# A change to a kernel

A Trainium2 kernel in Tile. Each change is traced through the code before it is run; then its result is given, and at the end why.

## The inputs

From the reference program:

~~~python
D_MODEL = 1024
BATCH = 1
SEQ = 1024
DEPTH = 1
MLSTM_HEADS = 4
MLSTM_WIDTH = D_MODEL
MLSTM_HEAD_DIM = MLSTM_WIDTH // MLSTM_HEADS
MLSTM_CHUNK = 128
CONV_WIDTH = 4
S5_WIDTH = D_MODEL // 2
S5_GROUP = 16
S5_GROUPS = S5_WIDTH // S5_GROUP
S5_STATE = 64
DT_MIN = 0.001
DT_MAX = 0.1
N_BRANCHES = 2
NORM_EPS = 1e-6
IN_TOTAL = 3 * MLSTM_WIDTH + 2 * MLSTM_HEADS + 2 * S5_WIDTH + N_BRANCHES * D_MODEL
kernel_name = "hybrid_mlstm_s5_gated_block"
_first_inputs = setup_inputs
_narrow_inputs = setup_inputs
~~~

The reference program's inputs, by name, type and shape:

~~~text
x: float32 [1, 1024, 1024]
norm_pre_g: float32 [1, 1024]
w_in: float32 [1, 1024, 6152]
conv_w: float32 [1, 4, 1024]
conv_b: float32 [1, 1024]
w_q: float32 [1, 4, 256, 256]
w_k: float32 [1, 4, 256, 256]
w_v: float32 [1, 4, 256, 256]
b_i: float32 [1, 4]
b_f: float32 [1, 4]
head_g: float32 [1, 1024]
skip_a: float32 [1, 1024]
w_a_out: float32 [1, 1024, 1024]
lam_re: float32 [1, 32, 64]
lam_im: float32 [1, 32, 64]
log_dt: float32 [1, 32]
B_re: float32 [1, 32, 64, 16]
B_im: float32 [1, 32, 64, 16]
C_re: float32 [1, 32, 16, 64]
C_im: float32 [1, 32, 16, 64]
D_skip: float32 [1, 32, 16]
w_glu: float32 [1, 512, 512]
b_glu: float32 [1, 512]
w_b_out: float32 [1, 512, 1024]
w_o: float32 [1, 1024, 1024]
norm_post_g: float32 [1, 1024]
~~~

## The kernel

This version passes the check below. Parts that the changes do not touch are left out, as marked.

~~~python
import math
from collections import deque
from contextlib import ExitStack
import concourse.bass as bass
import concourse.tile as tile
from concourse import mybir
from concourse._compat import with_exitstack
from concourse.masks import make_identity
F32 = mybir.dt.float32
F32R = mybir.dt.float32r
I32 = mybir.dt.int32
AF = mybir.ActivationFunctionType
ALU = mybir.AluOpType
PSUM = bass.MemoryType.PSUM
P = 128
L = 1024
D = 1024
KT = D // P
H = 4
DH = 256
NCH = 8
G = 32
GP = 16
NS = 64
NG = 16
TS = 8
DV = DH + 2
EPS = 1e-6
NEG = -1.0e30
OFF_U, OFF_Z, OFF_O, OFF_IF, OFF_UB, OFF_ZB, OFF_G = 0, 1024, 2048, 3072, 3080, 3592, 4104
@with_exitstack
def hybrid_block(ctx, tc, x, norm_pre_g, w_in, conv_w, conv_b, w_q, w_k, w_v, b_i, b_f, head_g,
# ... lines 33 to 36 left out
    V, A, PE, PL, SY = nc.vector, nc.scalar, nc.tensor, nc.gpsimd, nc.sync
    def sbpool(name, bufs=1):
        return tc.tile_pool(name=name, bufs=bufs, reuse_waits="tile")
    main = ctx.enter_context(sbpool("main"))
    wp = ctx.enter_context(sbpool("wp", 2))
    ps = ctx.enter_context(tc.tile_pool(name="ps", bufs=1, space=PSUM))
    def bank():
        return ps.tile([P, 512], F32, tag="pp", bufs=3, name="pp")
    def mbank():
        return ps.tile([P, 512], F32, tag="pm", bufs=5, name="pm")
    dscr = ctx.enter_context(tc.tile_pool(name="dscr", bufs=1, space=bass.MemoryType.DRAM))
    t1_d = dscr.tile([D, L], F32, name="t1_d")
    t2_d = dscr.tile([D, L], F32, name="t2_d")
    zb_d = dscr.tile([512, L], F32, name="zb_d")
    yg_d = dscr.tile([512, L], F32, name="yg_d")
    gb_d = dscr.tile([D, L], F32, name="gb_d")
    pa_d = dscr.tile([D, L], F32, name="pa_d")
    yh_d = dscr.tile([768, L], F32, name="yh_d")
    yl_d = dscr.tile([768, L], F32, name="yl_d")
    cs_d = dscr.tile([D, L], F32, name="cs_d")
    sz_d = dscr.tile([D, L], F32, name="sz_d")
    so_d = dscr.tile([L, D], F32, name="so_d")
    int_d = dscr.tile([32, P], F32, name="int_d")
    nm_d = dscr.tile([32, P], F32, name="nm_d")
    ident = main.tile([P, P], F32, name="ident")
    make_identity(nc, ident)
    halfm = main.tile([P, 8], F32, name="halfm")
    PL.memset(halfm, -0.5)
    pending = deque()
    def store(dst, src):
        pending.append(lambda: SY.dma_start(dst, src))
    stage2 = []
    def defer(f, n=1):
        stage2.append([n, f])
    def step2():
        old = list(stage2)
        stage2.clear()
        for n, f in old:
            if n > 1:
                stage2.append([n - 1, f])
            else:
                f()
    def flush2():
        while stage2:
            step2()
    def tick():
        while pending:
            pending.popleft()()
    xh = [main.tile([P, L], F32R, tag=f"xh{k}", name=f"xh{k}") for k in range(KT)]
    xl = [main.tile([P, L], F32R, tag=f"xl{k}", name=f"xl{k}") for k in range(KT)]
    def dma_w(parts, kt, ncol):
        step = max(1, 1056 // ncol)
        raws = []
        for k0 in range(0, kt, step):
            n = min(step, kt - k0)
            raw = wp.tile([P, n, ncol], F32, tag="wr", name="wr")
# ... lines 93 to 100 left out
    def split_w(kt, ncol, raws):
        wh = wp.tile([P, kt, ncol], F32R, tag="wh", name="wh")
        wl = wp.tile([P, kt, ncol], F32R, tag="wl", name="wl")
        for k0, n, raw in raws:
            A.activation(wh[:, k0:k0 + n, :], raw, AF.Copy)
            V.tensor_tensor(wl[:, k0:k0 + n, :], raw, wh[:, k0:k0 + n, :].bitcast(F32),
                            op=ALU.subtract)
        return wh, wl
# ... lines 109 to 111 left out
    ready = deque()
    def plan(key, parts, kt, ncol):
        order.append((key, parts, kt, ncol))
    def fetch():
        if order and not raw_q:
            key, parts, kt, ncol = order.popleft()
            raw_q.append((key, kt, ncol, dma_w(parts, kt, ncol)))
    def pump():
        if not ready:
            fetch()
            if raw_q:
                key, kt, ncol, raws = raw_q.popleft()
                ready.append((key, split_w(kt, ncol, raws)))
        pending.append(fetch)
    def take(key, ahead=True):
        pump()
        k, w = ready.popleft()
        assert k == key, (k, key)
        if ahead:
            pump()
        return w
    def win_piece(off, n=256):
        return [w0[:, off:off + n]]
    def dot3(o, lh, ll, rh, rl, k, first, last):
        PE.matmul(o, lh, rh, start=first, stop=False)
        PE.matmul(o, lh, rl, start=False, stop=False)
        PE.matmul(o, ll, rh, start=False, stop=last)
    def proj_cm(o, w, mcol, rh, rl, sl, ks=None, first=True, last=True):
        wh, wl = w
        ks = list(range(len(rh))) if ks is None else ks
        for i, k in enumerate(ks):
            dot3(o, wh[:, i, mcol:mcol + P], wl[:, i, mcol:mcol + P], rh[k][:, sl], rl[k][:, sl], k,
                 first and i == 0, last and i == len(ks) - 1)
    def proj_tm(o, lhs_h, lhs_l, w, c0, n, nk):
        wh, wl = w
        for k in range(nk):
            dot3(o, lhs_h(k), lhs_l(k), wh[:, k, c0:c0 + n], wl[:, k, c0:c0 + n], k, k == 0,
                 k == nk - 1)
    HS = [slice(0, 512), slice(512, 1024)]
    fillers = deque()
    def run(u):
        tick()
        pre, body = u
        if pre:
            pre()
        if fillers and fillers[0][0]:
            fillers[0][0]()
            fillers[0] = (None,) + fillers[0][1:]
        new = len(stage2)
        body()
        fresh = stage2[new:]
        del stage2[new:]
        step2()
        stage2.extend(fresh)
    def fill(n=1):
        for _ in range(n):
            if fillers:
                run(fillers.popleft())
    def unit(body, pre=None):
        return (pre, body)
    for i in range(1):
        plan(("g", i), win_piece(OFF_G + 256 * i), KT, 256)
    for i in range(2):
        plan(("ub", i), win_piece(OFF_UB + 256 * i), KT, 256)
    for i in range(1, 8):
        plan(("g", i), win_piece(OFF_G + 256 * i), KT, 256)
    for i in range(2):
        plan(("zb", i), win_piece(OFF_ZB + 256 * i), KT, 256)
    plan("glu", [w_glu[0]], 4, 512)
    for i in range(2):
        plan(("yb", i), [w_b_out[0][:, 512 * i:512 * i + 512]], 4, 512)
    for h in range(H):
        if h == 0:
            plan(("o", 0), [w0[:, OFF_O:OFF_O + 256], w0[:, OFF_IF:OFF_IF + 8]], KT, 264)
        else:
            plan(("z", h), win_piece(OFF_Z + DH * h), KT, 256)
            plan(("o", h), win_piece(OFF_O + DH * h), KT, 256)
        if h == 0:
            plan(("z", h), win_piece(OFF_Z + DH * h), KT, 256)
        plan(("u", h), win_piece(OFF_U + DH * h), KT, 256)
        plan(("qkv", h), [w_q[0, h], w_k[0, h], w_v[0, h]], 2, 768)
    for i in range(4):
        plan(("ya", i), [w_a_out[0][0:768, 256 * i:256 * i + 256]], 6, 256)
    plan("ya3", [w_a_out[0][768:1024, :]], 2, 1024)
    for i in range(4):
        plan(("wo", i), [w_o[0][:, 256 * i:256 * i + 256]], KT, 256)
    pa = ExitStack()
    gp_ = pa.enter_context(sbpool("gp", 3))
    prep = ExitStack()
    xp = prep.enter_context(sbpool("xp", 8))
    ssx = xp.tile([P, NCH], F32, tag="ssx", bufs=1, name="ssx")
    def load_x(t):
        xt = xp.tile([P, D], F32, tag="xt", name="xt")
        SY.dma_start(xt, x[0, t * P:(t + 1) * P, :])
        return xt
    def norm_x(t, xt):
        s = ssx[:, t:t + 1]
        jk = xp.tile([P, D], F32, tag="junk", bufs=2, name="junk")
        A.activation(jk, xt, AF.Square, accum_out=s)
        PL.tensor_scalar(s, s, 1.0 / D, EPS, op0=ALU.mult, op1=ALU.add)
        PL.tensor_tensor(s, s, halfm[:, 0:1], op=ALU.pow)
        V.tensor_scalar(xt, xt, s, None, op0=ALU.mult)
    def evac_x(hf, k, pt):
        A.activation(xh[k][:, HS[hf]], pt, AF.Copy, scale=gpre[:, k:k + 1])
        V.scalar_tensor_tensor(xl[k][:, HS[hf]], pt, gpre[:, k:k + 1],
                               xh[k][:, HS[hf]].bitcast(F32), op0=ALU.mult, op1=ALU.subtract)
    def trans_x(hf, k, xts):
        pt = mbank()
        for t in range(4):
            PE.transpose(pt[:, t * P:(t + 1) * P], xts[t][:, k * P:(k + 1) * P], ident)
        evac_x(hf, k, pt)
    def spill_tanh(o, dst):
        t = gp_.tile([P, 512], F32, tag="tg", bufs=3, name="tg")
        A.activation(t, o, AF.Tanh, scale=0.5)
        store(dst, t)
    cur = {}
    def g_unit(i, m, hf):
        if m == 0 and hf == 0:
            cur["g"] = take(("g", i))
        o = bank()
        proj_cm(o, cur["g"], m * P, xh, xl, HS[hf])
        ct = 2 * i + m
        dst = (t1_d if ct < 8 else t2_d)[(ct % 8) * P:(ct % 8 + 1) * P, HS[hf]]
        spill_tanh(o, dst)
    def zb_unit(i, m, hf):
        if m == 0 and hf == 0:
            cur["zb"] = take(("zb", i))
        o = bank()
        proj_cm(o, cur["zb"], m * P, xh, xl, HS[hf])
        t = gp_.tile([P, 512], F32, tag="tg", bufs=3, name="tg")
        A.activation(t, o, AF.Tanh, scale=0.5)
        V.scalar_tensor_tensor(t, t, 1.0, o, op0=ALU.add, op1=ALU.mult)
        ct = 2 * i + m
        store(zb_d[ct * P:(ct + 1) * P, HS[hf]], t)
    xts = [load_x(t) for t in range(4)]
    NPAR = 68
    prow = xp.tile([NPAR, P], F32, tag="prow", bufs=1, name="prow")
# ... lines 249 to 257 left out
    par = main.tile([P, NPAR], F32, name="par")
# ... lines 259 to 276 left out
    V.tensor_scalar(bgl, bgl, 0.5, None, op0=ALU.mult)
# ... lines 278 to 291 left out
    def b4k(name, shape, bufs=1, tag=None):
        return sp.tile(list(shape), F32, tag=tag or name, bufs=bufs, name=name)
    def ub_unit(pc, j):
        if j == 0:
            cur["ub"] = take(("ub", pc))
            for q in range(2):
                u0s[2 * pc + q] = b4k("u0", (P, 8, TS, NG), 4)
        o = bank()
        proj_tm(o[:, :256], lambda k: xh[k][:, j::TS], lambda k: xl[k][:, j::TS], cur["ub"], 0, 256,
                KT)
        for q in range(2):
            A.copy(u0s[2 * pc + q][:, :, j, :],
                   o[:, q * P:(q + 1) * P].rearrange("p (g m) -> p g m", m=NG))
    def ut_half(b, hb):
        if hb == 0:
            ut[b] = b4k("ut", (P, 8, P), 4)
        pt = mbank()
        for g in range(4):
            PE.transpose(pt[:, g * P:(g + 1) * P],
                         u0s[b][:, 4 * hb + g].rearrange("p j m -> p (j m)"), ident)
        A.copy(ut[b][:, 4 * hb:4 * hb + 4].rearrange("p g c -> p (g c)"), pt)
    ub_steps = deque((pc, j) for pc in range(2) for j in range(TS))
    def ubstep():
        if ub_steps:
            pc, j = ub_steps.popleft()
            run(unit(lambda: ub_unit(pc, j)))
            if pc and j % 2:
                ut_half(j // 4, j // 2 % 2)
    def small(name, shape=(P, GP)):
        return sp.tile(list(shape), F32, name=name, tag=name)
    prm = sp.tile([GP, 3, P], F32, name="prm", tag="w_i")
# ... lines 323 to 332 left out
    craw = sp.tile([P, 2, 2, P], F32, name="craw", tag="w_r")
# ... lines 334 to 344 left out
    pt = mbank()
# ... lines 346 to 350 left out
    pt = mbank()
# ... lines 352 to 359 left out
    ubstep()
    def tt(o, a, b, op):
        V.tensor_tensor(o, a, b, op=op)
    def mul(o, a, b):
        tt(o, a, b, ALU.mult)
# ... lines 365 to 373 left out
        V.tensor_scalar(w_, k_, 127.0, magic, op0=ALU.add, op1=ALU.add)
        V.tensor_scalar(w_.bitcast(I32), w_.bitcast(I32), 23, None, op0=ALU.logical_shift_left)
# ... lines 376 to 403 left out
    A.activation(hs, rr, AF.Sin, scale=0.5)
# ... lines 405 to 444 left out
    def bc(a, shape):
        return a.to_broadcast(shape)
    ubstep()
    cmul(pw_r[:, :, 2], pw_i[:, :, 2], a_r, a_i, a_r, a_i)
    for lo, n in ((2, 2), (4, 4)):
# ... lines 450 to 487 left out
        for hf in range(2):
# ... lines 489 to 491 left out
        for hf in range(2):
# ... lines 493 to 501 left out
        sh = [P, 4, TS, NG]
# ... lines 503 to 507 left out
        sh = [P, 4, 9, NG]
# ... lines 509 to 531 left out
    def s5_w(b):
        q = st[b]
        wt = b4k("wt", (P, 2, 4, P))
        for ri, w in enumerate(q["w"]):
            pt = mbank()
            for g in range(4):
                PE.transpose(pt[:, g * P:(g + 1) * P], w[:, g].rearrange("p s m -> p (s m)"), ident)
            A.copy(wt[:, ri].rearrange("p g c -> p (g c)"), pt)
        q["wt"] = wt
# ... lines 541 to 578 left out
        V.tensor_tensor_scan(zr, rf, zr, 0.0, op0=ALU.mult, op1=ALU.add)
        V.tensor_tensor_scan(zi, rf, zi, 0.0, op0=ALU.mult, op1=ALU.add)
# ... lines 581 to 614 left out
    def s5_out(b):
        ysb = st[b]["y"]
        yg = b4k("yg", (P, L), 4, "u0")
        for th_ in range(2):
            pt = mbank()
            for t in range(4):
                PE.transpose(pt[:, t * P:(t + 1) * P],
                             ysb[:, 4 * th_ + t].rearrange("p g n -> p (g n)"), ident)
            A.activation(yg.rearrange("p (c t) -> p t c", t=TS)[:, 4 * th_:4 * th_ + 4, :],
                         pt.rearrange("p (t c) -> p t c", t=4), AF.Gelu_apprx_tanh)
        store(yg_d[b * P:(b + 1) * P, :], yg)
# ... lines 626 to 655 left out
    for k in range(4):
        a = gq.tile([P, L], F32, name=f"yg{k}")
        SY.dma_start(a, yg_d[k * P:(k + 1) * P, :])
        hi = gq.tile([P, L], F32R, name=f"ygh{k}")
        lo = gq.tile([P, L], F32R, name=f"ygl{k}")
        A.activation(hi, a, AF.Copy)
        V.tensor_tensor(lo, a, hi.bitcast(F32), op=ALU.subtract)
# ... lines 663 to 665 left out
    ybh = [gq.tile([P, L], F32R, name=f"ybh{k}") for k in range(4)]
    ybl = [gq.tile([P, L], F32R, name=f"ybl{k}") for k in range(4)]
    aux = {}
    def load_aux(key, src):
        t = gq.tile([P, 512], F32, tag="aux", bufs=4, name="aux")
        SY.dma_start(t, src)
        aux[key] = t
    def glu_unit(m, hf):
        if m == 0 and hf == 0:
            cur["glu"] = take("glu")
        zt_ = aux.pop((0, m, hf))
        o = bank()
        proj_cm(o, cur["glu"], m * P, ygh, ygl, HS[hf])
        t = gp_.tile([P, 512], F32, tag="tg", bufs=3, name="tg")
        A.activation(t, o, AF.Tanh, scale=0.5, bias=bgl[:, m:m + 1])
        V.scalar_tensor_tensor(t, t, 1.0, yg[m][:, HS[hf]], op0=ALU.add, op1=ALU.mult)
        mul(t, t, zt_)
        A.activation(ybh[m][:, HS[hf]], t, AF.Copy)
        tt(ybl[m][:, HS[hf]], t, ybh[m][:, HS[hf]].bitcast(F32), ALU.subtract)
    def yb_unit(i, m, hf):
        if m == 0 and hf == 0:
            cur["yb"] = take(("yb", i))
        ct = 4 * i + m
        t2 = aux.pop((1, ct, hf))
        o = bank()
        proj_cm(o, cur["yb"], m * P, ybh, ybl, HS[hf])
        V.scalar_tensor_tensor(t2, t2, 1.0, o, op0=ALU.add, op1=ALU.mult)
        store(gb_d[ct * P:(ct + 1) * P, HS[hf]], t2)
    fill(2)
    tick()
    for hf in range(2):
        for m in range(4):
            fillers.append(unit(lambda m=m, hf=hf: glu_unit(m, hf),
                                lambda m=m, hf=hf: load_aux((0, m, hf), zb_d[m * P:(m + 1) * P, HS[hf]])))
    for i in range(2):
        for hf in range(2):
            for m in range(4):
                ct = 4 * i + m
                fillers.append(unit(lambda i=i, m=m, hf=hf: yb_unit(i, m, hf),
                                    lambda ct=ct, hf=hf: load_aux((1, ct, hf), t2_d[ct * P:(ct + 1) * P, HS[hf]])))
    while fillers:
        fill()
    tick()
    gl.close()
    pa.close()
    hb_ = ExitStack()
    hp = hb_.enter_context(sbpool("hp"))
    def ht(shape, name, bufs, dt_=F32):
        return hp.tile(list(shape), dt_, tag=name, bufs=bufs, name=name)
    def const(shape, name):
        return hp.tile(list(shape), F32, name=name, tag=name)
# ... lines 717 to 719 left out
    tri = const((P, P), "tri")
    PL.memset(tri, 1.0)
    PL.affine_select(tri, tri, pattern=[[1, P]], compare_op=ALU.is_ge, fill=0.0, base=0,
                     channel_multiplier=-1)
    msk = const((P, P), "msk")
    PL.memset(msk, 0.0)
    PL.affine_select(msk, msk, pattern=[[1, P]], compare_op=ALU.is_ge, fill=NEG, base=0,
                     channel_multiplier=-1)
    onc = const((P, 1), "onc")
    PL.memset(onc, 1.0)
    gall = const((P, 8, NCH), "gall")
    so = {}
    def o_unit(h, c):
        if c == 0:
            cur["o"] = take(("o", h))
        n = 264 if h == 0 else 256
        o = bank()
        cs = slice(c * P, (c + 1) * P)
        proj_tm(o[:, :n], lambda k: xh[k][:, cs], lambda k: xl[k][:, cs], cur["o"], 0, n, KT)
        t = ht((P, DH), "sow", 2)
        A.activation(t, o[:, :DH], AF.Tanh, scale=0.5)
        store(so_d[cs, h * DH:(h + 1) * DH], t)
        if h and c == NCH - 1:
            pump()
        if h == 0:
            tt(gall[:, :, c], o[:, 256:264], bif, ALU.add)
    aT = {}
    def gates_1():
        ig, fx = gall[:, 0:4, :].rearrange("p h c -> p (h c)"), gall[:, 4:8, :].rearrange("p h c -> p (h c)")
        ab, e, z, z2, pl, lf = (const((P, 32), n) for n in ("g_ab", "g_e", "g_z", "g_z2", "g_pl", "g_lf"))
        V.scalar_tensor_tensor(ab, fx, -1.0, fx, op0=ALU.mult, op1=ALU.max)
        A.activation(e, ab, AF.Exp, scale=-1.0)
        V.tensor_scalar(z, e, 2.0, None, op0=ALU.add)
        V.reciprocal(z, z)
# ... lines 754 to 760 left out
        V.tensor_scalar(lf, fx, 0.0, None, op0=ALU.min)
        V.scalar_tensor_tensor(lf, pl, -2.0, lf, op0=ALU.mult, op1=ALU.add)
        aT["lf"], aT["ig"] = lf, ig
    def gates_2():
        lf, ig = aT["lf"], aT["ig"]
        pb = mbank()
        PE.matmul(pb[:, 0:32], tri, lf, start=True, stop=True)
        b_t, a_t = const((P, 32), "g_b"), const((P, 32), "g_a")
        A.copy(b_t, pb[:, 0:32])
        tt(a_t, ig, b_t, ALU.subtract)
        aT["a"], aT["b"] = a_t, b_t
    def gates_3():
        lf, a_t = aT["lf"], aT["a"]
        p2 = mbank()
        PE.transpose(p2[:32, :P], a_t, ident)
        cm = ht((32, P), "hr", 5)
        at_ = ht((32, P), "hr", 5)
        V.tensor_copy(at_, p2[:32, :P])
        V.tensor_tensor_scan(cm, at_, at_, NEG, op0=ALU.max, op1=ALU.max)
        aT["cm"] = cm
    def gates_4():
        lf, cm = aT["lf"], aT["cm"]
        p3 = mbank()
        PE.transpose(p3[:1, 0:32], cm[:, P - 1:P], ident[:32, :32])
        p4 = mbank()
        PE.matmul(p4[:1, 0:32], onc, lf, start=True, stop=True)
        rows = const((1, 3, 32), "g_rows")
        V.tensor_copy(rows[:, 0, :], p3[:1, 0:32])
        V.tensor_copy(rows[:, 1, :], p4[:1, 0:32])
        PL.memset(rows[:, 2, :], NEG)
        for h in range(H):
            s = slice(8 * h, 8 * h + 7)
            V.tensor_tensor_scan(rows[:, 2, 8 * h + 1:8 * h + 8], rows[:, 0, s], rows[:, 1, s], NEG,
                                 op0=ALU.max, op1=ALU.add)
        aT["rows"] = rows
    def gates_5():
        rows, cm, b_t = aT["rows"], aT["cm"], aT["b"]
        p5 = mbank()
        PE.matmul(p5[:32, 0:1], rows[:, 2, :], onc[0:1, :], start=True, stop=True)
        mp = const((32, 1), "g_mp")
        V.tensor_copy(mp, p5[:32, 0:1])
        M = ht((32, P), "hr", 5)
        V.tensor_scalar(M, cm, mp, None, op0=ALU.max)
        it = ht((32, P), "hr", 5)
        A.activation(it, M, AF.Exp, scale=-1.0, bias=mp)
        SY.dma_start(int_d, it)
        nm = ht((32, P), "hr", 5)
        V.tensor_scalar(nm, M, -1.0, None, op0=ALU.mult)
        SY.dma_start(nm_d, nm)
        aT["M"] = M
    def gates_6():
        M, b_t = aT["M"], aT["b"]
        p6 = mbank()
        PE.transpose(p6[:, 0:32], M, ident[:32, :32])
        eb = const((P, 32), "g_eb")
        tt(eb, p6[:, 0:32], b_t, ALU.add)
        A.activation(eb, eb, AF.Exp, scale=-1.0)
        aT["E"] = eb
    dts, its = {}, {}
    def decay_load(h, q):
        r0 = 8 * h + 4 * q
        d_ = ht((P, 4, P), "dec", 3)
        SY.dma_start(d_, nm_d[r0:r0 + 4, :].partition_broadcast(P))
        i_ = ht((P, 4, P), "int", 3)
        SY.dma_start(i_, int_d[r0:r0 + 4, :].partition_broadcast(P))
        dts[h, q], its[h, q] = d_, i_
    def decay(h, q):
        r0 = 8 * h + 4 * q
        d_ = dts[h, q]
        tt(d_, d_, bc(msk.unsqueeze(1), [P, 4, P]), ALU.add)
        for c in range(4):
            A.activation(d_[:, c, :], d_[:, c, :], AF.Exp, bias=aT["a"][:, r0 + c:r0 + c + 1])
    csk, szt, uhl, chl = {}, {}, {}, {}
    halo = {}
    def u_unit(h, m, hf):
        if m == 0 and hf == 0:
            cur["u"] = take(("u", h), h == 0)
        o = bank()
        proj_cm(o, cur["u"], m * P, xh, xl, HS[hf])
        ct = 2 * h + m
        hi, lo = ht((P, 512), "hlh", 6, F32R), ht((P, 512), "hll", 6, F32R)
        A.activation(hi, o, AF.Copy)
        tt(lo, o, hi.bitcast(F32), ALU.subtract)
        uhl[h, m, hf] = (hi, lo)
        acc = ht((P, 512), "t2k", 5)
        A.activation(acc, o, AF.Identity, scale=cw[:, 3, ct:ct + 1], bias=cb[:, ct:ct + 1])
        if hf == 0:
            hl_ = ht((P, 4), "halo", 4)
            V.tensor_copy(hl_[:, 0:3], o[:, 509:512])
            halo[h, m] = hl_
        for j in (2, 1, 0):
            s = 3 - j
            V.scalar_tensor_tensor(acc[:, s:], o[:, :512 - s], cw[:, j, ct:ct + 1], acc[:, s:],
                                   op0=ALU.mult, op1=ALU.add)
            if hf == 1:
                V.scalar_tensor_tensor(acc[:, :s], halo[h, m][:, 3 - s:3], cw[:, j, ct:ct + 1],
                                       acc[:, :s], op0=ALU.mult, op1=ALU.add)
        defer(lambda: u_act(h, m, hf, acc), 2 if m and hf else 1)
    def u_act(h, m, hf, acc):
        ct = 2 * h + m
        t = ht((P, 512), "t2k", 5)
        A.activation(t, acc, AF.Tanh, scale=0.5)
        V.scalar_tensor_tensor(acc, t, 1.0, acc, op0=ALU.add, op1=ALU.mult)
        hi, lo = ht((P, 512), "hlh", 6, F32R), ht((P, 512), "hll", 6, F32R)
        A.activation(hi, acc, AF.Copy)
        tt(lo, acc, hi.bitcast(F32), ALU.subtract)
        chl[h, m, hf] = (hi, lo)
        cs_ = ht((P, 512), "t2k", 5)
        PL.tensor_scalar(cs_, acc, sk[:, ct:ct + 1], 0.0, op0=ALU.mult, op1=ALU.add)
        store(cs_d[ct * P:(ct + 1) * P, HS[hf]], cs_)
    def z_unit(h, m, hf):
        if m == 0 and hf == 0:
            cur["z"] = take(("z", h))
        o = bank()
        proj_cm(o, cur["z"], m * P, xh, xl, HS[hf])
        t = ht((P, 512), "t2k", 5)
        A.activation(t, o, AF.Tanh, scale=0.5)
        V.scalar_tensor_tensor(t, t, 1.0, o, op0=ALU.add, op1=ALU.mult)
        ct = 2 * h + m
        store(sz_d[ct * P:(ct + 1) * P, HS[hf]], t)
    qt, kt, vt = {}, {}, {}
    def v_unit(h, hf):
        if hf == 0:
            cur["qkv"] = take(("qkv", h), False)
        w = cur["qkv"]
        v_ = ht((P, 4, DV), "v", 2)
        PL.memset(v_[:, :, DH:DH + 1], 1.0)
        PL.memset(v_[:, :, DH + 1:DV], 0.0)
        for c in range(4):
            o = bank()
            cs = slice(c * P, (c + 1) * P)
            proj_tm(o[:, :DH], lambda k: uhl[h, k, hf][0][:, cs], lambda k: uhl[h, k, hf][1][:, cs],
                    w, 2 * DH, DH, 2)
            A.copy(v_[:, c, :DH], o[:, :DH])
        vt[h, hf] = v_
        if hf == 1:
            pump()
    def qk_unit(h, hf, which):
        w = cur["qkv"]
        r = ht((P, 2, 512), "qk"[which], 2)
        for m in range(2):
            o = bank()
            proj_cm(o, w, which * DH + m * P, [chl[h, k, hf][0] for k in range(2)],
                    [chl[h, k, hf][1] for k in range(2)], slice(0, 512))
            A.activation(r[:, m, :], o, AF.Copy, scale=0.5 if which == 0 else 0.5 / 16.0)
        (qt if which == 0 else kt)[h, hf] = r
    hst = {}
    def load_so(h, c):
        t = ht((P, DH), "so", 3)
        SY.dma_start(t, so_d[c * P:(c + 1) * P, h * DH:(h + 1) * DH])
        so[h, c] = t
    def load_cz(h, hf):
        for m in range(2):
            ct = 2 * h + m
            for dst, src in ((csk, cs_d), (szt, sz_d)):
                t = ht((P, 512), "cz", 4)
                SY.dma_start(t, src[ct * P:(ct + 1) * P, HS[hf]])
                dst[h, m, hf] = t
    def attn_a(h, c):
        hf, cl = c // 4, c % 4
        sl = slice(cl * P, (cl + 1) * P)
        q_, k_ = qt[h, hf], kt[h, hf]
        d_, i_ = dts[h, hf], its[h, hf]
        sc = mbank()
        for m in range(2):
            PE.matmul(sc[:, :P], k_[:, m, sl], q_[:, m, sl], start=m == 0, stop=m == 1)
        s_ = ht((P, P), "sT", 2)
        mul(s_, sc[:, :P], d_[:, cl, :])
        q2 = None
        if c > 0:
            q2 = ht((P, 2, P), "q2", 2)
            mul(q2, q_[:, :, sl], bc(i_[:, cl, :].unsqueeze(1), [P, 2, P]))
        ks_ = None
        if c < NCH - 1:
            pt = mbank()
            for m in range(2):
                PE.transpose(pt[:, m * P:(m + 1) * P], k_[:, m, sl], ident)
            ks_ = ht((P, DH), "ks", 2)
            A.activation(ks_, pt[:, :DH], AF.Copy, scale=d_[:, cl, P - 1:P])
        hst[h, c] = (s_, q2, ks_)
    ctm = {}
    def attn_b(h, c):
        hf, cl = c // 4, c % 4
        s_, q2, ks_ = hst.pop((h, c))
        v_ = vt[h, hf][:, cl, :]
        r = 8 * h + c
        if c < NCH - 1:
            new = ht((P, 2, DV), "ct", 2)
            for m in range(2):
                pc = mbank()
                PE.matmul(pc[:, :DV], ks_[:, m * P:(m + 1) * P], v_, start=True, stop=True)
                if c == 0:
                    A.copy(new[:, m, :], pc[:, :DV])
                else:
                    V.scalar_tensor_tensor(new[:, m, :], ctm["c"][:, m, :],
                                           its[h, hf][:, cl, P - 1:P], pc[:, :DV], op0=ALU.mult,
                                           op1=ALU.add)
        o = mbank()
        PE.matmul(o[:, :DV], s_, v_, start=True, stop=c == 0)
        if c > 0:
            for m in range(2):
                PE.matmul(o[:, :DV], q2[:, m, :], ctm["c"][:, m, :], start=False, stop=m == 1)
        if c < NCH - 1:
            ctm["c"] = new
        if cl == 0:
            hst["rd"] = ht((P, 4), "rd", 2)
            hst["ss"] = ht((P, 4), "ss", 2)
            hst["hr"] = []
        rd, ss = hst["rd"], hst["ss"]
        V.tensor_scalar(rd[:, cl:cl + 1], o[:, DH:DH + 1], -1.0, aT["E"][:, r:r + 1], op0=ALU.mult,
                        op1=ALU.max)
        tt(rd[:, cl:cl + 1], o[:, DH:DH + 1], rd[:, cl:cl + 1], ALU.max)
        V.reciprocal(rd[:, cl:cl + 1], rd[:, cl:cl + 1])
        hr = ht((P, DH), "hr", 5)
        V.scalar_tensor_tensor(hr, so.pop((h, c)), 1.0, o[:, :DH], op0=ALU.add, op1=ALU.mult)
        jk = ht((P, DH), "jk", 1)
        A.activation(jk, hr, AF.Square, scale=rd[:, cl:cl + 1], accum_out=ss[:, cl:cl + 1])
        hst["hr"].append(hr)
    yh, yl = {}, {}
    def attn_c(h, hf):
        rd, ss, hrs = hst["rd"], hst["ss"], hst["hr"]
        PL.tensor_scalar(ss, ss, 0.25 / DH, EPS, op0=ALU.mult, op1=ALU.add)
        PL.tensor_tensor(ss, ss, halfm[:, 0:4], op=ALU.pow)
        PL.tensor_tensor(ss, ss, rd, op=ALU.mult)
        for c in range(4):
            V.tensor_scalar(hrs[c], hrs[c], ss[:, c:c + 1], None, op0=ALU.mult)
        return hrs
    def attn_d(h, hf, hrs):
        ts_ = []
        for m in range(2):
            ct = 2 * h + m
            pt = mbank()
            for c in range(4):
                PE.transpose(pt[:, c * P:(c + 1) * P], hrs[c][:, m * P:(m + 1) * P], ident)
            t = ht((P, 512), "t2k", 5)
            V.scalar_tensor_tensor(t, pt, hg[:, ct:ct + 1], csk.pop((h, m, hf)), op0=ALU.mult,
                                   op1=ALU.add)
            mul(t, t, szt.pop((h, m, hf)))
            ts_.append(t)
        defer(lambda: attn_e(h, hf, ts_))
    def attn_e(h, hf, ts_):
        outs = []
        for m in range(2):
            ct = 2 * h + m
            if h < H - 1:
                outs.append((ht((P, 512), "t2k", 5, F32R), ts_[m].bitcast(F32R)))
            else:
                outs.append((yh[ct][:, HS[hf]], yl[ct][:, HS[hf]]))
            A.activation(outs[m][0], ts_[m], AF.Copy)
        for m in range(2):
            ct = 2 * h + m
            hi, lo = outs[m]
            tt(lo, ts_[m], hi.bitcast(F32), ALU.subtract)
            if h < H - 1:
                store(yh_d[ct * P:(ct + 1) * P, HS[hf]], hi.bitcast(F32))
                store(yl_d[ct * P:(ct + 1) * P, HS[hf]], lo.bitcast(F32))
    ysteps = deque()
    def alloc_y():
        for k in range(KT):
            yh[k] = main.tile([P, L], F32R, tag=f"xh{k}", name=f"yh{k}")
            yl[k] = main.tile([P, L], F32R, tag=f"xl{k}", name=f"yl{k}")
        ysteps.extend((k, hf) for hf in range(2) for k in range(6))
    def ystep(n):
        for _ in range(min(n, len(ysteps))):
            k, hf = ysteps.popleft()
            SY.dma_start(yh[k][:, HS[hf]].bitcast(F32), yh_d[k * P:(k + 1) * P, HS[hf]])
            SY.dma_start(yl[k][:, HS[hf]].bitcast(F32), yl_d[k * P:(k + 1) * P, HS[hf]])
    yaux = {}
    def ya_pre(ct, hf, pool=None):
        rs = slice(ct * P, (ct + 1) * P)
        pool, a, b, n = (hp, "hlh", "hll", 6) if pool is None else (pool, "ft", "fpa", 5)
        t1 = pool.tile([P, 512], F32, tag=a, bufs=n, name="y_t1")
        SY.dma_start(t1, t1_d[rs, HS[hf]])
        gb = pool.tile([P, 512], F32, tag=b, bufs=n, name="y_gb")
        SY.dma_start(gb, gb_d[rs, HS[hf]])
        yaux[ct, hf] = (t1, gb)
    def ya_unit(i, m, hf):
        if m == 0 and hf == 0:
            cur["ya"] = take(("ya", i), True)
        ct = 2 * i + m
        rs = slice(ct * P, (ct + 1) * P)
        t1, gb = yaux.pop((ct, hf))
        o = bank()
        proj_cm(o, cur["ya"], m * P, yh, yl, HS[hf], ks=list(range(6)))
        V.scalar_tensor_tensor(t1, t1, 1.0, o, op0=ALU.add, op1=ALU.mult)
        V.scalar_tensor_tensor(gb, gb, 0.25, t1, op0=ALU.mult, op1=ALU.add)
        store(pa_d[rs, HS[hf]], gb)
    def proj_units(h):
        us = []
        for hf in range(2):
            for m in range(2):
                us.append(lambda m=m, hf=hf: u_unit(h, m, hf))
        os_ = [lambda c=c: o_unit(h, c) for c in range(NCH)]
        zs = [lambda m=m, hf=hf: z_unit(h, m, hf) for hf in range(2) for m in range(2)]
        return us, os_, zs
    def qkv_units(h):
        r = []
        for hf in range(2):
            r.append(lambda hf=hf: v_unit(h, hf))
            r.append(lambda hf=hf: qk_unit(h, hf, 0))
            r.append(lambda hf=hf: qk_unit(h, hf, 1))
        return r
    us, os_, zs = proj_units(0)
    qs = qkv_units(0)
    for f in os_:
        run(unit(f))
    gates_1()
    seq = [(zs[0], None), (zs[1], gates_2), (zs[2], gates_3), (zs[3], gates_4), (us[0], gates_5),
           (us[1], gates_6), (us[2], None), (qs[0], None), (us[3], None), (qs[1], None),
           (qs[2], lambda: decay(0, 0))]
    for f, g in seq:
        run(unit(f))
        if g:
            g()
        if g is gates_6:
            decay_load(0, 0)
            decay_load(0, 1)
    for h in range(H):
        fillers.extend(unit(f) for f in qs[3:])
        if h < H - 1:
            us, os_, zs = proj_units(h + 1)
            qs = qkv_units(h + 1)
            late = [qs[0], us[3], qs[1], qs[2]]
            mix = zs + os_[:2] + us[:1] + os_[2:4] + us[1:2] + os_[4:] + us[2:3]
            fillers.extend(unit(f) for f in mix)
        else:
            alloc_y()
            late = []
            for i in range(3):
                for hf in range(2):
                    for m in range(2):
                        fillers.append(unit(lambda i=i, m=m, hf=hf: ya_unit(i, m, hf),
                                            lambda ct=2 * i + m, hf=hf: ya_pre(ct, hf)))
        load_so(h, 0)
        load_so(h, 1)
        ystep(3)
        fill(1)
        attn_a(h, 0)
        done = None
        for c in range(NCH):
            if c % 4 == 1:
                load_cz(h, c // 4)
            fill()
            ystep(3)
            if c < NCH - 1:
                attn_a(h, c + 1)
            attn_b(h, c)
            if c < NCH - 2:
                load_so(h, c + 2)
            if c % 4 == 3:
                done = attn_c(h, c // 4)
            if c % 4 == 2 and h < H - 1:
                decay_load(h + 1, c // 4)
            if c == 5 and h < H - 1:
                decay(h + 1, 0)
            if c == 1:
                decay(h, 1)
            if h < H - 1 or c % 2 == 0:
                fill()
            if c == 4:
                attn_d(h, 0, done)
        fill(2)
        attn_d(h, 1, done)
        for f in late:
            run(unit(f))
        while fillers:
            fill()
        tick()
    flush2()
    hb_.close()
    fp = ctx.enter_context(sbpool("fp"))
    gpo = fp.tile([P, D], F32, name="gpo")
# ... lines 1133 to 1135 left out
    def mg_pre(ct, hf):
        rs = slice(ct * P, (ct + 1) * P)
        t1 = fp.tile([P, 512], F32, tag="ft", bufs=5, name="ft")
        SY.dma_start(t1, t1_d[rs, HS[hf]])
        pr = fp.tile([P, 512], F32, tag="fpa", bufs=5, name="fpa")
        SY.dma_start(pr, pa_d[rs, HS[hf]])
        maux[ct, hf] = (t1, pr)
    def mg_unit(ct, hf):
        if ct == 0 and hf == 0:
            cur["ya3"] = take("ya3", False)
        t1, pr = maux.pop((ct, hf))
        o = bank()
        proj_cm(o, cur["ya3"], ct * P, yh, yl, HS[hf], ks=[6, 7])
        V.scalar_tensor_tensor(t1, t1, 1.0, o, op0=ALU.add, op1=ALU.mult)
        tt(t1, t1, pr, ALU.add)
        mh[ct, hf] = fp.tile([P, 512], F32R, name=f"mh{ct}{hf}")
        ml[ct, hf] = fp.tile([P, 512], F32R, name=f"ml{ct}{hf}")
        A.activation(mh[ct, hf], t1, AF.Copy)
        defer(lambda: tt(ml[ct, hf], t1, mh[ct, hf].bitcast(F32), ALU.subtract))
    ob, xres = {}, {}
    sso = fp.tile([P, NCH, 4], F32, name="sso")
    def wo_unit(i, t):
        if t == 0:
            cur["wo"] = take(("wo", i), i > 0)
        if i == 0:
            ob[t] = main.tile([P, D], F32, tag=f"xh{t}", name=f"ob{t}")
            xres[t] = main.tile([P, D], F32, tag=f"xl{t}", name=f"xr{t}")
        if i == 1:
            SY.dma_start(xres[t], x[0, t * P:(t + 1) * P, :])
        hf = t // 4
        sl = slice((t % 4) * P, (t % 4 + 1) * P)
        o = bank()
        proj_tm(o[:, :256], lambda k: mh[k, hf][:, sl], lambda k: ml[k, hf][:, sl], cur["wo"], 0, 256,
                KT)
        cs = slice(256 * i, 256 * (i + 1))
        jk = fp.tile([P, 256], F32, tag="fjk", bufs=2, name="fjk")
        A.activation(jk, o[:, :256], AF.Square, accum_out=sso[:, t, i:i + 1])
        mul(ob[t][:, cs], o[:, :256], gpo[:, cs])
        if i == 3:
            s = fp.tile([P, 1], F32, tag="fs", bufs=4, name="fs")
# ... lines 1176 to 1183 left out
    def mgf(ct, hf):
        fillers.append(unit(lambda: mg_unit(ct, hf), lambda: mg_pre(ct, hf)))
    def yaf(m, hf):
        fillers.append(unit(lambda: ya_unit(3, m, hf), lambda: ya_pre(6 + m, hf, fp)))
# ... lines 1188 to 1196 left out
    for ct in range(5, KT):
        mgf(ct, 0)
    for ct in range(KT):
# ... lines 1200 to 1213 left out
_INS = ["x", "norm_pre_g", "w_in", "conv_w", "conv_b", "w_q", "w_k", "w_v", "b_i", "b_f", "head_g",
        "skip_a", "w_a_out", "lam_re", "lam_im", "log_dt", "B_re", "B_im", "C_re", "C_im", "D_skip",
        "w_glu", "b_glu", "w_b_out", "w_o", "norm_post_g"]
_OUTS = [((1, 1024, 1024), "float32")]
def kernel(**inputs):
# ... lines 1219 to 1225 left out
    for name in _INS:
        a = _np.ascontiguousarray(inputs[name])
        arrays[f"in_{name}_dram"] = a
        args.append(nc.dram_tensor(f"in_{name}_dram", a.shape, _mybir.dt.from_np(a.dtype),
                                   kind="ExternalInput").ap())
    for i, (shape, dtype) in enumerate(_OUTS):
        d = _mybir.dt.from_np(_np.dtype(dtype))
        args.append(nc.dram_tensor(f"out_{i}_dram", shape, d, kind="ExternalOutput").ap())
# ... lines 1234 to 1238 left out
~~~

## The check

Each version is built for the chip and then run in the instruction-level simulator with its race detector on. The run must end, and the outputs must be finite and agree with the reference within bounds. A version can fail by a data race, a semaphore race, a deadlock, NaN or inf, wrong values, a read of memory that it has not written, or a refusal by the build. The simulator fills memory that was never written with NaN and refuses most reads of bytes that still belong to an earlier tile. Tile gives a tile its slot at its first write; tiles of one tag take their slots in the order in which the code first writes them, while other ready work may be reordered; a deadlock over slots is found when the kernel is built.

## Change 1, to the kernel above

~~~diff
--- before.py
+++ after.py
@@ -184,10 +184,8 @@
         if h == 0:
             plan(("o", 0), [w0[:, OFF_O:OFF_O + 256], w0[:, OFF_IF:OFF_IF + 8]], KT, 264)
         else:
-            plan(("z", h), win_piece(OFF_Z + DH * h), KT, 256)
             plan(("o", h), win_piece(OFF_O + DH * h), KT, 256)
-        if h == 0:
-            plan(("z", h), win_piece(OFF_Z + DH * h), KT, 256)
+        plan(("z", h), win_piece(OFF_Z + DH * h), KT, 256)
         plan(("u", h), win_piece(OFF_U + DH * h), KT, 256)
         plan(("qkv", h), [w_q[0, h], w_k[0, h], w_v[0, h]], 2, 768)
     for i in range(4):
@@ -731,7 +729,7 @@
     so = {}
     def o_unit(h, c):
         if c == 0:
-            cur["o"] = take(("o", h))
+            cur["o"] = take(("o", h), h == 0)
         n = 264 if h == 0 else 256
         o = bank()
         cs = slice(c * P, (c + 1) * P)
@@ -739,8 +737,6 @@
         t = ht((P, DH), "sow", 2)
         A.activation(t, o[:, :DH], AF.Tanh, scale=0.5)
         store(so_d[cs, h * DH:(h + 1) * DH], t)
-        if h and c == NCH - 1:
-            pump()
         if h == 0:
             tt(gall[:, :, c], o[:, 256:264], bif, ALU.add)
     aT = {}
@@ -819,9 +815,9 @@
     dts, its = {}, {}
     def decay_load(h, q):
         r0 = 8 * h + 4 * q
-        d_ = ht((P, 4, P), "dec", 3)
+        d_ = ht((P, 4, P), "dec", 2)
         SY.dma_start(d_, nm_d[r0:r0 + 4, :].partition_broadcast(P))
-        i_ = ht((P, 4, P), "int", 3)
+        i_ = ht((P, 4, P), "int", 2)
         SY.dma_start(i_, int_d[r0:r0 + 4, :].partition_broadcast(P))
         dts[h, q], its[h, q] = d_, i_
     def decay(h, q):
@@ -838,7 +834,7 @@
         o = bank()
         proj_cm(o, cur["u"], m * P, xh, xl, HS[hf])
         ct = 2 * h + m
-        hi, lo = ht((P, 512), "hlh", 6, F32R), ht((P, 512), "hll", 6, F32R)
+        hi, lo = ht((P, 512), "hlh", 5, F32R), ht((P, 512), "hll", 5, F32R)
         A.activation(hi, o, AF.Copy)
         tt(lo, o, hi.bitcast(F32), ALU.subtract)
         uhl[h, m, hf] = (hi, lo)
@@ -861,9 +857,9 @@
         t = ht((P, 512), "t2k", 5)
         A.activation(t, acc, AF.Tanh, scale=0.5)
         V.scalar_tensor_tensor(acc, t, 1.0, acc, op0=ALU.add, op1=ALU.mult)
-        hi, lo = ht((P, 512), "hlh", 6, F32R), ht((P, 512), "hll", 6, F32R)
+        hi, lo = ht((P, 512), "hlh", 5, F32R), ht((P, 512), "hll", 5, F32R)
         A.activation(hi, acc, AF.Copy)
-        tt(lo, acc, hi.bitcast(F32), ALU.subtract)
+        PL.tensor_tensor(lo, acc, hi.bitcast(F32), op=ALU.subtract)
         chl[h, m, hf] = (hi, lo)
         cs_ = ht((P, 512), "t2k", 5)
         PL.tensor_scalar(cs_, acc, sk[:, ct:ct + 1], 0.0, op0=ALU.mult, op1=ALU.add)
@@ -878,32 +874,38 @@
         V.scalar_tensor_tensor(t, t, 1.0, o, op0=ALU.add, op1=ALU.mult)
         ct = 2 * h + m
         store(sz_d[ct * P:(ct + 1) * P, HS[hf]], t)
+        if h and m and hf:
+            pump()
     qt, kt, vt = {}, {}, {}
     def v_unit(h, hf):
         if hf == 0:
             cur["qkv"] = take(("qkv", h), False)
         w = cur["qkv"]
-        v_ = ht((P, 4, DV), "v", 2)
-        PL.memset(v_[:, :, DH:DH + 1], 1.0)
-        PL.memset(v_[:, :, DH + 1:DV], 0.0)
-        for c in range(4):
+        vh, vl = ht((P, 4, DV), "vh", 2, F32R), ht((P, 4, DV), "vl", 2, F32R)
+        PL.memset(vh[:, :, DH:DH + 1].bitcast(F32), 1.0)
+        PL.memset(vh[:, :, DH + 1:DV].bitcast(F32), 0.0)
+        PL.memset(vl[:, :, DH:DV].bitcast(F32), 0.0)
+        for c in range(0, 4, 2):
             o = bank()
-            cs = slice(c * P, (c + 1) * P)
-            proj_tm(o[:, :DH], lambda k: uhl[h, k, hf][0][:, cs], lambda k: uhl[h, k, hf][1][:, cs],
-                    w, 2 * DH, DH, 2)
-            A.copy(v_[:, c, :DH], o[:, :DH])
-        vt[h, hf] = v_
-        if hf == 1:
-            pump()
+            for j in range(2):
+                cs = slice((c + j) * P, (c + j + 1) * P)
+                proj_tm(o[:, j * DH:(j + 1) * DH], lambda k: uhl[h, k, hf][0][:, cs],
+                        lambda k: uhl[h, k, hf][1][:, cs], w, 2 * DH, DH, 2)
+            o = o.rearrange("p (c d) -> p c d", c=2)
+            A.activation(vh[:, c:c + 2, :DH], o, AF.Copy)
+            tt(vl[:, c:c + 2, :DH], o, vh[:, c:c + 2, :DH].bitcast(F32), ALU.subtract)
+        vt[h, hf] = (vh, vl)
     def qk_unit(h, hf, which):
         w = cur["qkv"]
-        r = ht((P, 2, 512), "qk"[which], 2)
+        r = ht((P, 2, 512), "qk"[which], 1)
         for m in range(2):
             o = bank()
             proj_cm(o, w, which * DH + m * P, [chl[h, k, hf][0] for k in range(2)],
                     [chl[h, k, hf][1] for k in range(2)], slice(0, 512))
             A.activation(r[:, m, :], o, AF.Copy, scale=0.5 if which == 0 else 0.5 / 16.0)
         (qt if which == 0 else kt)[h, hf] = r
+        if which:
+            pump()
     hst = {}
     def load_so(h, c):
         t = ht((P, DH), "so", 3)
@@ -924,44 +926,59 @@
         sc = mbank()
         for m in range(2):
             PE.matmul(sc[:, :P], k_[:, m, sl], q_[:, m, sl], start=m == 0, stop=m == 1)
-        s_ = ht((P, P), "sT", 2)
+        s_, sh, sl_ = ht((P, P), "sT", 1), ht((P, P), "sTh", 2, F32R), ht((P, P), "sTl", 2, F32R)
         mul(s_, sc[:, :P], d_[:, cl, :])
-        q2 = None
+        qh = ql = ksh = ksl = None
         if c > 0:
-            q2 = ht((P, 2, P), "q2", 2)
+            q2 = ht((P, 2, P), "q2", 1)
+            qh, ql = ht((P, 2, P), "q2h", 2, F32R), ht((P, 2, P), "q2l", 2, F32R)
             mul(q2, q_[:, :, sl], bc(i_[:, cl, :].unsqueeze(1), [P, 2, P]))
-        ks_ = None
+        A.activation(sh, s_, AF.Copy)
         if c < NCH - 1:
             pt = mbank()
             for m in range(2):
                 PE.transpose(pt[:, m * P:(m + 1) * P], k_[:, m, sl], ident)
-            ks_ = ht((P, DH), "ks", 2)
-            A.activation(ks_, pt[:, :DH], AF.Copy, scale=d_[:, cl, P - 1:P])
-        hst[h, c] = (s_, q2, ks_)
+            ksh, ksl = ht((P, DH), "ksh", 2, F32R), ht((P, DH), "ksl", 2, F32R)
+            A.activation(ksh, pt[:, :DH], AF.Copy, scale=d_[:, cl, P - 1:P])
+        if c > 0:
+            A.activation(qh, q2, AF.Copy)
+        tt(sl_, s_, sh.bitcast(F32), ALU.subtract)
+        if c < NCH - 1:
+            V.scalar_tensor_tensor(ksl, pt[:, :DH], d_[:, cl, P - 1:P], ksh.bitcast(F32),
+                                   op0=ALU.mult, op1=ALU.subtract)
+        if c > 0:
+            tt(ql, q2, qh.bitcast(F32), ALU.subtract)
+        hst[h, c] = (sh, sl_, qh, ql, ksh, ksl)
     ctm = {}
     def attn_b(h, c):
         hf, cl = c // 4, c % 4
-        s_, q2, ks_ = hst.pop((h, c))
-        v_ = vt[h, hf][:, cl, :]
+        sh, sl_, qh, ql, ksh, ksl = hst.pop((h, c))
+        vh, vl = vt[h, hf][0][:, cl, :], vt[h, hf][1][:, cl, :]
         r = 8 * h + c
+        if c == 0:
+            ctm["f"] = ht((P, 2, DV), "ct", 1)
+        cf = ctm["f"]
         if c < NCH - 1:
-            new = ht((P, 2, DV), "ct", 2)
             for m in range(2):
                 pc = mbank()
-                PE.matmul(pc[:, :DV], ks_[:, m * P:(m + 1) * P], v_, start=True, stop=True)
+                ms = slice(m * P, (m + 1) * P)
+                dot3(pc[:, :DV], ksh[:, ms], ksl[:, ms], vh, vl, 0, True, True)
                 if c == 0:
-                    A.copy(new[:, m, :], pc[:, :DV])
+                    A.copy(cf[:, m, :], pc[:, :DV])
                 else:
-                    V.scalar_tensor_tensor(new[:, m, :], ctm["c"][:, m, :],
-                                           its[h, hf][:, cl, P - 1:P], pc[:, :DV], op0=ALU.mult,
-                                           op1=ALU.add)
+                    V.scalar_tensor_tensor(cf[:, m, :], cf[:, m, :], its[h, hf][:, cl, P - 1:P],
+                                           pc[:, :DV], op0=ALU.mult, op1=ALU.add)
         o = mbank()
-        PE.matmul(o[:, :DV], s_, v_, start=True, stop=c == 0)
+        dot3(o[:, :DV], sh, sl_, vh, vl, 0, True, c == 0)
         if c > 0:
+            ch_, cl_ = ctm["hl"]
             for m in range(2):
-                PE.matmul(o[:, :DV], q2[:, m, :], ctm["c"][:, m, :], start=False, stop=m == 1)
+                dot3(o[:, :DV], qh[:, m, :], ql[:, m, :], ch_[:, m, :], cl_[:, m, :], 0, False, m == 1)
         if c < NCH - 1:
-            ctm["c"] = new
+            ch_, cl_ = ht((P, 2, DV), "cth", 1, F32R), ht((P, 2, DV), "ctl", 1, F32R)
+            A.activation(ch_, cf, AF.Copy)
+            tt(cl_, cf, ch_.bitcast(F32), ALU.subtract)
+            ctm["hl"] = (ch_, cl_)
         if cl == 0:
             hst["rd"] = ht((P, 4), "rd", 2)
             hst["ss"] = ht((P, 4), "ss", 2)
@@ -972,9 +989,9 @@
         tt(rd[:, cl:cl + 1], o[:, DH:DH + 1], rd[:, cl:cl + 1], ALU.max)
         V.reciprocal(rd[:, cl:cl + 1], rd[:, cl:cl + 1])
         hr = ht((P, DH), "hr", 5)
-        V.scalar_tensor_tensor(hr, so.pop((h, c)), 1.0, o[:, :DH], op0=ALU.add, op1=ALU.mult)
-        jk = ht((P, DH), "jk", 1)
-        A.activation(jk, hr, AF.Square, scale=rd[:, cl:cl + 1], accum_out=ss[:, cl:cl + 1])
+        sg = so.pop((h, c))
+        V.scalar_tensor_tensor(hr, sg, 1.0, o[:, :DH], op0=ALU.add, op1=ALU.mult)
+        A.activation(sg, hr, AF.Square, scale=rd[:, cl:cl + 1], accum_out=ss[:, cl:cl + 1])
         hst["hr"].append(hr)
     yh, yl = {}, {}
     def attn_c(h, hf):
@@ -1028,7 +1045,7 @@
     yaux = {}
     def ya_pre(ct, hf, pool=None):
         rs = slice(ct * P, (ct + 1) * P)
-        pool, a, b, n = (hp, "hlh", "hll", 6) if pool is None else (pool, "ft", "fpa", 5)
+        pool, a, b, n = (hp, "hlh", "hll", 5) if pool is None else (pool, "ft", "fpa", 5)
         t1 = pool.tile([P, 512], F32, tag=a, bufs=n, name="y_t1")
         SY.dma_start(t1, t1_d[rs, HS[hf]])
         gb = pool.tile([P, 512], F32, tag=b, bufs=n, name="y_gb")
@@ -1036,7 +1053,7 @@
         yaux[ct, hf] = (t1, gb)
     def ya_unit(i, m, hf):
         if m == 0 and hf == 0:
-            cur["ya"] = take(("ya", i), True)
+            cur["ya"] = take(("ya", i), i > 0)
         ct = 2 * i + m
         rs = slice(ct * P, (ct + 1) * P)
         t1, gb = yaux.pop((ct, hf))
@@ -1076,13 +1093,16 @@
             decay_load(0, 0)
             decay_load(0, 1)
     for h in range(H):
-        fillers.extend(unit(f) for f in qs[3:])
+        fillers.append(unit(qs[3]))
+        qk1 = [unit(f) for f in qs[4:]]
         if h < H - 1:
             us, os_, zs = proj_units(h + 1)
             qs = qkv_units(h + 1)
             late = [qs[0], us[3], qs[1], qs[2]]
-            mix = zs + os_[:2] + us[:1] + os_[2:4] + us[1:2] + os_[4:] + us[2:3]
+            mix = os_ + [zs[0], zs[1], us[0], zs[2], us[1], zs[3], us[2]]
             fillers.extend(unit(f) for f in mix)
+            for f in reversed(qk1):
+                fillers.insert(6, f)
         else:
             alloc_y()
             late = []
@@ -1091,9 +1111,11 @@
                     for m in range(2):
                         fillers.append(unit(lambda i=i, m=m, hf=hf: ya_unit(i, m, hf),
                                             lambda ct=2 * i + m, hf=hf: ya_pre(ct, hf)))
+            for f in reversed(qk1):
+                fillers.insert(5, f)
         load_so(h, 0)
         load_so(h, 1)
-        ystep(3)
+        ystep(6)
         fill(1)
         attn_a(h, 0)
         done = None
@@ -1101,7 +1123,7 @@
             if c % 4 == 1:
                 load_cz(h, c // 4)
             fill()
-            ystep(3)
+            ystep(6)
             if c < NCH - 1:
                 attn_a(h, c + 1)
             attn_b(h, c)
@@ -1109,13 +1131,15 @@
                 load_so(h, c + 2)
             if c % 4 == 3:
                 done = attn_c(h, c // 4)
-            if c % 4 == 2 and h < H - 1:
+            if c % 4 == 3 and h < H - 1:
                 decay_load(h + 1, c // 4)
             if c == 5 and h < H - 1:
                 decay(h + 1, 0)
             if c == 1:
                 decay(h, 1)
-            if h < H - 1 or c % 2 == 0:
+            if c == 2:
+                fill(2)
+            elif c % 4 != 3 if h < H - 1 else c % 2 == 0:
                 fill()
             if c == 4:
                 attn_d(h, 0, done)
~~~

### Trace

1. The hunks, in order.
- Plan: for h>0 the weight order becomes o, z, u, qkv.
- `o_unit`: `take(("o", h), h == 0)`, and its end `pump()` goes.
- `decay_load`: tags dec and int go from 3 to 2 buffers.
- `u_unit`, `u_act`: hlh and hll go from 6 to 5, and chl's lo moves to GpSimd.
- `z_unit`: new `pump()` at m=hf=1, h>0.
- `v_unit`: v becomes vh/vl in F32R, with two chunks per PSUM bank.
- `qk_unit`: q and k go to 1 buffer, with `pump()` after each k.
- `attn_a`/`attn_b`: operands split into hi/lo. The state is one ct tile with cth/ctl. jk goes and its junk lands in `sg`.
- `ya_pre`, `ya_unit`: 5 buffers; ahead only for i>0.
- Main loop: new filler order, `ystep(6)`, decay_load at c%4==3, new fill counts.

2. Do takes match the plan? The first trip h=0 runs o0 (ahead z0), z0 (ahead u0), u0 (ahead qkv0), qkv0. Fillers with h=0 then are qs3, o0..o4, qs4, qs5, o5..o7, z0, z1, u0, z2, u1, z3, u2, 18 in all. qs2's pump made o1 ready; o1 is taken without ahead; qs5's pump makes z1; z's take makes u1; z3's pump makes qkv1. The assert `k == key` holds, and h=1 and h=2 repeat it.

3. Must all 18 run before `late`, which takes qkv? Fills: 1 first, 8 at loop heads, second fills at c=0,1,4,5,6 (5), two at c=2, and `fill(2)`: 1+8+5+2+2 = 18. The last one is u2, so qs0 comes after it.

4. Can a wh slot be claimed while its weights still have later readers? There are two slots, alternating: o1 in slot 1, z1 in slot 2 (qkv0's, whose last reader qs5 comes just before the pump), u1 in slot 1 (all o units are earlier), qkv1 in slot 2 (the pump follows z3's matmuls), o2 in slot 1 (the pump at qs2 follows us3). The interleaving u0, z2, u1, z3 keeps exactly z and u live. At h=3, ya0 is in slot 1, qkv3 in slot 2 until qs5, whose pump makes ya1; ya1's take then makes ya2 in ya0's slot after four ya0 units. `i > 0` prevents an earlier claim. No cycle here.

5. Five hlh slots: do first writes ever need a tile read only later? `run` executes deferred work at the end of the next unit. The sequence is U00, C00, U10, C10, U01 (five). qs0 reads U00 and U10; at its end C01 is the sixth, with both free. us3 writes U11, the seventh. C11 has defer 2, so it is written at the end of qs2, after qs1 and qs2 read C00 and C10. The h=0 order U00, U10, C00, U01, C10 reaches qs0 with five as well. At the next head u0 comes after qs5, so C01 and C11 are dead.

6. h=3 with ya_pre in these tags: before qs3's body the pre for the first ya runs, with U01, U11, C01 and C11 live. That is tile five. Afterwards U01 and U11 are free, and three slots serve current, next and the stored gb, whose store is issued by `tick` before the next pre. It fits.

7. t2k has five slots and a new interleaving. After c=4, attn_d holds two; z0 adds one, attn_e two outs: five, all stored at z1's tick. At z2's end: acc, z2's t, the u_act t, cs_: four. After u2: acc and two ts; at qs0's end t and cs_ make five; acc and t have had their last readers when attn_e takes two outs. The maximum is five, reached but not passed.

8. q and k with one buffer: does qs4 overwrite q of hf 0 too early? Fillers 6 and 7 run in `fill(2)` at c=2, after `attn_a(h, 3)` in the same trip, the last reader of hf 0. `attn_a(h, 4)` at c=3 has the new data. For h=3: f0, then c=0 takes f1 and f2, c=1 f3, c=2 f4, then f5=qs4 and f6=qs5, matching `insert(5, f)`. In `late`, qs1 follows `attn_a(h, 7)`.

9. dec/int with two: `decay_load(h+1, 0)` at c=3 follows `attn_b(h, 3)`, the last user of `its[h, 0]`. At c=7, `dts[h, 1]` was last used by attn_a(h,7) at c=6. `decay(h+1, 0)` at c=5 follows the load.

10. Are yh columns loaded before ya reads them? `ystep(6)` before `fill(1)` loads hf 0, k 0..5; the one at c=0 loads hf 1, while the first hf 1 unit is f3 at c=1. The yh_d stores of head 2 are pending after qs0 of `late` and issued by the tick of us3. All readers of xh end at us3 of h=2.

11. v's PSUM: two 256-column groups share a bank. The Trainium skill's PSUM page says a `first_mm` matmul clears bits, not data, over the bank. Group j=0 has its three products for both k done before j=1 starts, so its data survive and no later matmul adds to it. 512 fp32 fill exactly one bank. vh's columns 256 and 257 and vl's are memset; columns 0..255 come from ACT and Vector for c=0 and c=2. Every byte is written.

12. State: at c=0 cf is copied in full; at c=1 cf is updated in place while the output uses `ctm["hl"]` of c=0, read before the new `ch_` claims the single slot. At c=7 the last hl, from c=6, is used. That is the old recurrence. The `dot3` argument order is lh, ll, rh, rl at all three calls, and the start flag is set only on the first matmul of each group. The lo-by-lo product is dropped, as in the projections.

13. Other operands. GpSimd's `PL.tensor_tensor(lo, acc, hi...)` touches SBUF only, as it must. Each Vector subtract has one PSUM input. `sg` is dead after hr; its Square output is junk, and load_so(h, c+2) follows it. sT and q2 with one buffer have both readers inside the same attn_a; qh, sh and ksh have two, for attn_a(c+1) before attn_b(c). The memsets write F32 views of F32R tiles; 1.0 and 0.0 are exact in any rounding. Whether a builder check objects to such a producer is not shown by any printed line. The skill does not say.

14. Space in hp, bytes per partition: -4096 (hlh, hll), -4096 (dec, int), +8256 (v), -8192 (q, k), +1536 (sT), +3072 (q2), +2048 (ks), +2080 (ct), -1024 (jk): -416. It shrinks.

15. Partly unseen: dma_w, wo_unit; the changes leave their use in the same order. No fault followed from a step. The riskiest access is qs4's rewrite of the single q slot, closed by `if c == 2: fill(2)` after `attn_a(h, c + 1)`; the memset views leave some doubt. The forecast is a pass.

Verdict before the run: it passes the check (chance of passing: 78 in 100).

### Result

The version passed the check.

## Why change 1 passed

A near version read memory that it had not written, or went out of bounds:

~~~text
RuntimeError: Attempt to read data for sbuf tensor yh3_8070 (id: 985) accessed memory that's potentially conflicting with
  - xh3_91 (line 85, id: 11)
~~~

From that version to this one:

~~~diff
--- before.py
+++ after.py
@@ -1124,5 +1124,5 @@
                 load_cz(h, c // 4)
             fill()
-            ystep(3)
+            ystep(6)
             if c < NCH - 1:
                 attn_a(h, c + 1)
~~~

At h=3 the fillers run as `qs[3]`, then the four i=0 `ya_unit`s, because `fillers.insert(5, f)` puts `qs[4:]` after them. The trips are f0 before the loop, f1 and f2 at c=0, and f3 at c=1. f3 is `ya_unit(0, 0, 1)`, whose `ks=list(range(6))` reads the hf 1 half of yh0..yh5.

`ysteps` holds twelve entries, hf 0 first. The call before the loop, `ystep(6)`, loads hf 0. The `ystep(6)` at c=0 follows f1 and loads all of hf 1, one trip ahead of f3.

With `ystep(3)` there, only hf 1 of k=0, 1, 2 has been loaded when f3 is written; k=3..5 come after it, at c=1. The first half read unwritten is yh3, whose slot was xh3's (tag `xh{k}`). The message names this pair, `yh3` against `xh3`. The rule comes from the check: most reads of bytes that still belong to an earlier tile, before the new tile writes them, are refused.

The passing kernel could use threes: there `qs[3:]` came first, f3 and f4 were hf 0 units, and f5, the first hf 1 unit, ran after the `ystep(3)` of c=2, the fourth call, so twelve loads stood before it.

On a chip. No chip run of this version is shown, and a pass in the simulator leaves that open.

The trace in hindsight. The forecast was right. Step 10 decided it: it placed hf 1's loads in the `ystep` at c=0 and the first hf 1 unit at f3 in c=1, which is the margin that the near run loses. Step 13 has a false phrase, "Each Vector subtract has one PSUM input": `tt(sl_, s_, sh.bitcast(F32), ...)`, `tt(ql, q2, ...)` and `tt(cl_, cf, ...)` have none, and those making vl and ksl have one, so at most one. The other counts agree on recount, the 18 fills and the -416 bytes included. The pass settles, for the build and simulator, step 13's doubt about memsets through F32 views. Step 15's "the changes leave their use in the same order" is false for `dma_w`: with the plan hunk it fetches o before z for h>0, as step 1 says; the two pieces have the same shape, so this does no harm. Step 15 also rests on left-out `dma_w` and `wo_unit` lines; step 4's weight slots rest on `dma_w`'s too.

To carry over. When a change moves consumers earlier in a filler queue fed by a paced loader, count for the first consumer of each half how many loads the code has written before it, including the loader call in the trip just before.
